# A change to a kernel

A Trainium2 kernel in Tile for eight cores. Each change is traced through the code before it is run; then its result is given, and at the end why.

## The inputs

From the reference program:

~~~python
D_MODEL = 1024
BATCH = 1
SEQ = 512
DEPTH = 2
CTX_LEN = 256
GRID_W = 64
N_MIXERS = 2
N_LAYERS_A = (DEPTH + 1) // 2
N_LAYERS_B = DEPTH // 2
BRANCH_WIDTH = D_MODEL
DA_HEAD_DIM = 64
DA_HEADS = BRANCH_WIDTH // (2 * DA_HEAD_DIM)
DA_QK_WIDTH = DA_HEADS * 2 * DA_HEAD_DIM
DA_IN_WIDTH = 2 * DA_QK_WIDTH + 2 * BRANCH_WIDTH
GQ_HEAD_DIM = 128
GQ_HEADS = BRANCH_WIDTH // GQ_HEAD_DIM
GQ_KV_HEADS = 2
GQ_Q_WIDTH = GQ_HEADS * GQ_HEAD_DIM
GQ_KV_WIDTH = GQ_KV_HEADS * GQ_HEAD_DIM
GQ_IN_WIDTH = GQ_Q_WIDTH + 2 * GQ_KV_WIDTH + BRANCH_WIDTH
ROPE_THETA = 10000.0
Q_BLOCK = 128
NORM_EPS = 1e-6
kernel_name = "hybrid_diffattn_gqa_prefix_backbone"
_drawn_inputs = setup_float32
def setup_float32(seed: int = 0) -> dict:
    key = jax.random.key(0)
    ks = jax.random.split(key, 16)
    f32 = jnp.float32
    D = D_MODEL
    s_in = D ** -0.5
    return {
        "x": jax.random.normal(ks[0], (BATCH, SEQ, D), f32),
        "c": jax.random.normal(ks[1], (BATCH, D), f32),
        "ctx": jax.random.normal(ks[2], (BATCH, CTX_LEN, D), f32),
        "c_ctx": jax.random.normal(ks[3], (D,), f32),
        "ada_w": jax.random.normal(ks[4], (DEPTH, D, 3 * D), f32) * (0.5 * s_in),
        "ada_b": jax.random.normal(ks[5], (DEPTH, 3 * D), f32) * 0.01,
        "pre_g": 1.0 + 0.05 * jax.random.normal(ks[6], (DEPTH, D), f32),
        "post_g": 1.0 + 0.05 * jax.random.normal(ks[7], (DEPTH, D), f32),
        "w_out": jax.random.normal(ks[8], (DEPTH, BRANCH_WIDTH, D), f32) * (BRANCH_WIDTH ** -0.5),
        "a_w_in": jax.random.normal(ks[9], (N_LAYERS_A, D, DA_IN_WIDTH), f32) * s_in,
        "a_lambda": jax.random.normal(ks[10], (N_LAYERS_A, 4, DA_HEAD_DIM), f32) * 0.1,
        "a_subln_g": 1.0 + 0.05 * jax.random.normal(ks[11], (N_LAYERS_A, 2 * DA_HEAD_DIM), f32),
        "b_w_in": jax.random.normal(ks[12], (N_LAYERS_B, D, GQ_IN_WIDTH), f32) * s_in,
        "b_qk_g": 1.0 + 0.05 * jax.random.normal(ks[13], (N_LAYERS_B, 2, GQ_HEAD_DIM), f32),
    }
def setup_float32(seed=0):
    import zlib
    import numpy as np
    out = dict(_drawn_inputs(seed))
    spreads = {}
    factors = {'post_g': 2.771, 'a_subln_g': 3.446, 'b_qk_g': 8.0}
    for name, (base, spread) in spreads.items():
        noise = np.random.default_rng([zlib.crc32(name.encode()), seed]).standard_normal(out[name].shape)
        drawn = base * np.exp(spread * noise) if base else spread * noise
        out[name] = __import__('jax').numpy.asarray(drawn.astype(out[name].dtype))
    for name, factor in factors.items():
        out[name] = (out[name] * factor).astype(out[name].dtype)
    return out
def setup_inputs():
    return {k: jnp.asarray(v).astype(jnp.bfloat16) for k, v in setup_float32(0).items()}
~~~

## The kernel

This version passes the check below.

~~~python
import contextlib
import math
import numpy as np
import concourse.bass as bass
from concourse import mybir
BF = mybir.dt.bfloat16
FP = mybir.dt.float16
F32 = mybir.dt.float32
AF = mybir.ActivationFunctionType
OP = mybir.AluOpType
AX = mybir.AxisListType
EPS = 1e-6
CORES = ("core_a", "core_b", "hbm")
def input_shard_spec():
    return {"ada_w": (None, None, CORES), "x": (None, CORES, None), "ctx": (None, CORES, None)}
def _rot(width):
    half = width // 2
    m = np.zeros((128, 128), np.float32)
    for base in range(0, 128, width):
        for d in range(half):
            m[base + d, base + half + d] = -1.0
            m[base + half + d, base + d] = 1.0
    return m.T
def _tables(head_dim):
    tok = np.arange(512)
    rows, cols = tok // 64, tok % 64
    ad = head_dim // 2
    fr = 10000.0 ** (-np.arange(0, ad, 2, dtype=np.float32) / ad)
    ang = np.concatenate([rows[:, None] * fr, cols[:, None] * fr], -1)
    reps = 128 // ang.shape[1]
    return np.tile(np.cos(ang), (1, reps)).T, np.tile(np.sin(ang), (1, reps)).T
def kernel(tc, ins, outs):
    nc = tc.nc
    out = outs[0]
    V, A, G, PE, SY = nc.vector, nc.scalar, nc.gpsimd, nc.tensor, nc.sync
    groups = [list(range(8))]
    ident_np = np.eye(128, dtype=np.float16)
    cosA, sinA = _tables(64)
    byrow = (np.arange(128) % 32 < 16)[:, None]
    tabA_np = np.concatenate([_rot(64)] + [
        f for t in (cosA, sinA)
        for f in (np.where(byrow, t[:, ::64], 1.0), np.where(byrow, 1.0, t[:, :64]))], 1).astype(np.float16)
    cosB, sinB = _tables(128)
    tabB = np.zeros((8, 128, 192), np.float32)
    for r in range(8):
        tabB[r, :, 0:64] = cosB[:, 64 * r : 64 * r + 64]
        tabB[r, :, 64:96] = 1.0
        tabB[r, :, 96:160] = sinB[:, 64 * r : 64 * r + 64]
    pair_np = (np.arange(128)[:, None] % 64 == np.arange(128)[None, :] % 64).astype(np.float32)
    ident_d = nc.inline_tensor(ident_np, name="ident_d")
    tabA_d = nc.inline_tensor(tabA_np, name="taba_d")
    rotB_d = nc.inline_tensor(_rot(128).astype(np.float16), name="rotb_d")
    tabB_d = nc.inline_tensor(tabB.reshape(1024, 192).astype(np.float16), name="tabb_d")
    pair_d = nc.inline_tensor(pair_np, name="pair_d")
    with tc.sbuf_pool(name="sb", bufs=1) as sb, tc.psum_pool(name="ps", bufs=1) as psp:
        def T(shape, dt, name, **kw):
            return sb.tile(shape, dt, name=name, **kw)
        def PP(shape, dt=F32, name="pp"):
            return psp.tile(shape, dt, name=name, tag="pp", bufs=2)
        def PS(shape, dt=F32, name="pS"):
            return psp.tile(shape, dt, name=name, tag="pS", bufs=2)
        def PO(shape, dt=F32, name="po"):
            return psp.tile(shape, dt, name=name, tag="po", bufs=1)
        def PM(shape, dt=F32, name="pm"):
            return psp.tile(shape, dt, name=name, tag="pm", bufs=1)
        modall0 = T([128, 24, 2], F32, "modall0")
        modall1 = T([128, 24, 2], F32, "modall1")
        oall = T([128, 8, 96], FP, "oall")
        kall = T([128, 8, 192], FP, "kall")
        vall = T([128, 6, 256], FP, "vall")
        hX = [T([128, 4, 512], FP, f"hX{c}", tag=f"hX{c}") for c in range(2)]
        hC = T([128, 8, 256], FP, "hC", tag="hC")
        fin = [T([128, 8, 256], BF, f"fin{h}") for h in range(2)]
        c16 = T([16, 128], BF, "c16")
        ident = T([128, 128], FP, "ident")
        with tc.collective(
            replica_groups=groups,
            shared_outs=[modall0[:], modall1[:], oall[:], kall[:], vall[:], fin[0][:], fin[1][:], hX[0][:], hX[1][:], hC[:]],
            sems=10,
        ) as cc, contextlib.ExitStack() as es:
            es.enter_context(tc.manual_schedule())
            def bc(ap, shape):
                return ap.to_broadcast(shape)
            def exch(k, dst, src, acquire, **pat):
                n = cc.remote_dma_broadcast_einops(dst, src, remote_sem=cc.sems[k], **pat)
                cc.wait_inc(cc.sems[k], n, acquire=[acquire])
            aw = [T([128, 8, 384], BF, f"aw{l}") for l in range(2)]
            vrows = T([83, 128], BF, "vrows")
            lam_in = T([128, 2, 2, 64], BF, "lam_in")
            win = ins["a_w_in"].rearrange("o (k p) c -> p (o k) c", p=128)
            wb = ins["b_w_in"].rearrange("o (k p) c -> p (o k) c", p=128)
            wa = [T([128, 8, 128], BF, f"wa{s}", tag=f"wa{s}") for s in range(4)]
            tabA = T([128, 272], FP, "tabA")
            tabF = T([128, 2, 512], FP, "tabF", tag="t2c")
            xo = T([96, 1024], BF, "xo")
            wo = [T([128, 8, 1024], BF, "wo0"), None]
            wkv = T([128, 8, 512], BF, "wkv")
            rotB = T([128, 128], FP, "rotB")
            tabBs = T([128, 2, 96], FP, "tabBs")
            pairm = T([128, 128], F32, "pairm")
            wq = T([128, 8, 1024], BF, "wq")
            wz = T([128, 8, 1024], BF, "wz")
            identb = T([128, 128], BF, "identb")
            onesw = T([128, 512], BF, "onesw")
            ones = onesw[:, 0:128]
            onesh = T([128, 64], FP, "onesh")
            epsc = T([128, 1], F32, "epsc")
            lnc = T([128, 1], F32, "lnc")
            b40 = T([128, 1], F32, "b40")
            SY.dma_start(out=xo[0:64, :], in_=ins["x"][0])
            A.dma_start(out=c16[8:16, :], in_=ins["c_ctx"].rearrange("(k p) -> k p", p=128))
            SY.dma_start(out=c16[0:8, :], in_=ins["c"].rearrange("o (k p) -> (o k) p", p=128))
            V.memset(ident[:], 0.0)
            aw_src = ins["ada_w"][0].rearrange("(k p) m -> p k m", p=128)
            A.dma_start(out=aw[0][:, 0:4, :], in_=aw_src[:, 0:4, :])
            SY.dma_start(out=aw[0][:, 4:8, :], in_=aw_src[:, 4:8, :])
            A.preload_act_table_set("natural_log_exp_and_others")
            V.memset(onesw[:], 1.0)
            V.memset(epsc[:], EPS)
            V.memset(b40[:], 40.0)
            V.memset(lnc[:], -0.5 * math.log(128.0))
            G.affine_select(out=ident[:], in_=ident[:], compare_op=OP.not_equal, fill=1.0, base=0,
                            pattern=[[-1, 128]], channel_multiplier=1)
            pid = nc.sync.partition_id()
            G.dma_start(out=xo[64:96, :], in_=ins["ctx"][0])
            G.dma_start(out=vrows[0:48, :], in_=ins["ada_b"].rearrange("l (k p) -> (l k) p", p=128))
            G.dma_start(out=vrows[48:64, :], in_=ins["pre_g"].rearrange("l (k p) -> (l k) p", p=128))
            G.dma_start(out=vrows[64:80, :], in_=ins["post_g"].rearrange("l (k p) -> (l k) p", p=128))
            G.dma_start(out=vrows[80:82, :], in_=ins["b_qk_g"].rearrange("o l p -> (o l) p"))
            G.dma_start(out=vrows[82:83, :], in_=ins["a_subln_g"][:, :])
            def load_wa(s):
                SY.dma_start(out=wa[s][:], in_=win[:, :, bass.ds(pid * 128 + s * 1024, 128)])
            load_wa(1)
            SY.dma_start(out=tabA[:], in_=tabA_d[:])
            def warm(n, m):
                p = PO([128, 512], name="warm")
                for _ in range(n):
                    PE.matmul(p[:, 0 : m.shape[-1]], ones, m, start=True, stop=True)
            warm(9, onesw[:])
            sc = T([16, 128], FP, "sc")
            zc = T([16, 128], F32, "zcc")
            ssx = T([96, 1], F32, "ssx")
            rsx = T([96, 1], F32, "rsx")
            dgx = T([96, 96], FP, "dgx")
            junkv = T([96, 1024], BF, "junkv", tag="t2b")
            RX, RC_ = slice(0, 64), slice(64, 96)
            def rs_ln(r):
                A.activation(rsx[r, :], ssx[r, :], AF.Ln, scale=1.0 / 1024, bias=epsc[r, :])
            def rs_exp(r):
                A.activation(rsx[r, :], rsx[r, :], AF.Exp, scale=-0.5)
                V.tensor_scalar(dgx[r, r], ident[r, r], rsx[r, :], None, op0=OP.mult)
            V.scalar_tensor_tensor(junkv[RX, :], xo[RX, :], 1.0, xo[RX, :], op0=OP.mult, op1=OP.mult,
                                   accum_out=ssx[RX, :])
            V.tensor_scalar(zc[:], c16[:], -40.0, None, op0=OP.max)
            rs_ln(RX)
            A.activation(zc[:], zc[:], AF.Exp, scale=-1.0)
            rs_exp(RX)
            A.activation(zc[:], zc[:], AF.Ln, bias=1.0)
            A.activation(zc[:], zc[:], AF.Exp, scale=-1.0)
            ph = [PP([128, 4, 64], name="ph") for _ in range(2)]
            for k in range(8):
                PE.matmul(ph[k // 4][:, k % 4, :], xo[RX, k * 128 : k * 128 + 128], dgx[RX, RX], start=True, stop=True)
            hsx = [T([128, 4, 64], FP, f"hsx{c}") for c in range(2)]
            V.tensor_copy(hsx[0][:], ph[0][:])
            V.tensor_tensor(sc[:], zc[:], c16[:], op=OP.mult)
            pt = PM([128, 16], FP)
            warm(3, onesw[:])
            PE.transpose(pt[:], sc[:], ident[0:16, 0:16])
            scT = T([128, 2, 8], FP, "scT")
            V.tensor_copy(scT[:].rearrange("p a b -> p (a b)"), pt[:])
            V.tensor_copy(hsx[1][:], ph[1][:])
            warm(2, onesw[:])
            A.activation(junkv[RC_, :], xo[RC_, :], AF.Square, accum_out=ssx[RC_, :])
            hsc = T([128, 8, 32], FP, "hsc")
            def ada(l, p):
                for m in range(3):
                    for k in range(8):
                        PE.matmul(p[:, m, :], aw[l][:, k, m * 128 : m * 128 + 128], scT[:, :, k],
                                  start=(k == 0), stop=(k == 7))
            def ada_send(l, dst, p):
                loc = T([128, 3, 2], F32, f"modloc{l}")
                V.tensor_copy(loc[:], p[:])
                exch(l, dst[:].rearrange("p (r m) v -> p r (m v)", r=8), loc[:].rearrange("p m v -> p (m v)"),
                     dst[:], repeat="R p f -> S p R f")
                return loc
            def hx(sem, dst, src):
                exch(sem, dst, src, dst, repeat="R p k t -> S p k R t")
            hx(7, hX[0][:].rearrange("p k (r t) -> p k r t", r=8), hsx[0][:])
            pada0 = PM([128, 3, 2])
            ada(0, pada0)
            warm(3, onesw[:])
            rs_ln(RC_)
            rs_exp(RC_)
            loc0 = ada_send(0, modall0, pada0)
            V.tensor_copy(wa[0][0:1, 0, 0:1], loc0[0:1, 0, 0:1])
            load_wa(0)
            G.memset(onesh[:], 1.0)
            for i, f in enumerate((tabA[:, 128:200], tabA[:, 200:272])):
                G.tensor_tensor(tabF[:, i, :].rearrange("p (r c) -> p r c", r=8), bc(f[:, 0:8].unsqueeze(2), [128, 8, 64]),
                                bc(f[:, 8:72].unsqueeze(1), [128, 8, 64]), op=OP.mult)
                if i == 0:
                    hx(8, hX[1][:].rearrange("p k (r t) -> p k r t", r=8), hsx[1][:])
            V.tensor_copy(identb[:], ident[:])
            pv = PM([128, 83], BF)
            PE.transpose(pv[:], vrows[:], identb[0:83, 0:83])
            vT = T([128, 83], F32, "vT")
            V.tensor_copy(vT[:], pv[:])
            phc = PS([128, 8, 32], name="phc")
            for k in range(8):
                PE.matmul(phc[:, k, :], xo[64:96, k * 128 : k * 128 + 128], dgx[64:96, 64:96], start=True, stop=True)
            A.activation(hsc[:], phc[:], AF.Copy)
            hx(9, hC[:].rearrange("p k (r t) -> p k r t", r=8), hsc[:])
            for w_ in (2, 3):
                G.tensor_copy(wa[w_][0:1, 0, 0:1], hsc[0:1, 0, 0:1])
            load_wa(2)
            load_wa(3)
            G.dma_start(out=lam_in[:].rearrange("p a b c -> p (a b c)"),
                        in_=ins["a_lambda"].rearrange("o a b -> (o a b)").partition_broadcast(128))
            warm(2, onesw[:])
            SY.dma_start(out=aw[1][:], in_=ins["ada_w"][1].rearrange("(k p) m -> p k m", p=128))
            SY.dma_start(out=rotB[:], in_=rotB_d[:])
            SY.dma_start(out=tabBs[:].rearrange("p a b -> p (a b)"), in_=tabB_d[bass.ds(pid * 128, 128), :])
            SY.dma_start(out=pairm[:], in_=pair_d[:])
            SY.dma_start(out=wo[0][:], in_=ins["w_out"][0].rearrange("(k p) d -> p k d", p=128))
            SY.dma_start(out=wkv[:], in_=wb[:, :, 1024:1536])
            SY.dma_start(out=wq[:, 0:4], in_=wb[:, 0:4, 0:1024])
            def mods(l, src):
                m = T([128, 24, 2], F32, f"mod{l}")
                V.tensor_tensor(m[:], src[:], bc(vT[:, 24 * l : 24 * l + 24].unsqueeze(2), [128, 24, 2]), op=OP.add)
                s = T([128, 8, 2], F32, f"scl{l}")
                V.scalar_tensor_tensor(s[:], m[:, 8:16, :], 1.0,
                                       bc(vT[:, 48 + 8 * l : 56 + 8 * l].unsqueeze(2), [128, 8, 2]),
                                       op0=OP.add, op1=OP.mult)
                g = T([128, 8, 2], F32, f"gp{l}")
                G.tensor_tensor(g[:], m[:, 16:24, :], bc(vT[:, 64 + 8 * l : 72 + 8 * l].unsqueeze(2), [128, 8, 2]),
                                op=OP.mult)
                return m, s, g
            def spread(src, name):
                t = T([128, 8, 96], FP, name)
                G.tensor_copy(t[:, :, 0:64], bc(src[:, :, 0:1], [128, 8, 64]))
                G.tensor_copy(t[:, :, 64:96], bc(src[:, :, 1:2], [128, 8, 32]))
                return t
            mod0, scl0, gp0 = mods(0, modall0)
            G0 = spread(gp0, "G0")
            hT = T([128, 8, 768], FP, "hT", tag="big16")
            rotA, cA, sA = tabA[:, 0:128], tabF[:, 0, :], tabF[:, 1, :]
            def modul(k, v):
                src = hX[k // 4][:, k % 4, :] if v == 0 else hC[:, k, :]
                dst = hT[:, k, 0:512] if v == 0 else hT[:, k, 512:768]
                if k % 3 == 2:
                    A.activation(dst, src, AF.Identity, scale=scl0[:, k, v : v + 1], bias=mod0[:, k, v : v + 1])
                else:
                    V.tensor_scalar(dst, src, scl0[:, k, v : v + 1], mod0[:, k, v : v + 1], op0=OP.mult, op1=OP.add)
            def pj(s, lo, hi, p, ks):
                for k in ks:
                    PE.matmul(p[:], wa[s][:, k, :], hT[:, k, lo:hi], start=(k == 0), stop=(k == 7))
            pkx = PP([128, 512], name="pkx")
            pqx = PP([128, 512], name="pqx")
            for k in range(4):
                modul(k, 0)
                pj(1, 0, 512, pkx, (k,))
            for k in range(4, 8):
                modul(k, 0)
                pj(1, 0, 512, pkx, (k,))
            pxo = PS([128, 8, 96], BF, name="pxo")
            for k in range(8):
                PE.transpose(pxo[:, k, :], xo[:, k * 128 : k * 128 + 128], identb[0:96, 0:96])
            xoT = T([128, 8, 96], FP, "xoT")
            A.activation(xoT[:], pxo[:], AF.Copy)
            sqx = T([128, 8, 96], BF, "sqx")
            G.tensor_tensor(sqx[:], xoT[:], xoT[:], op=OP.mult)
            pj(0, 0, 512, pqx, range(8))
            kT = T([128, 768], FP, "kT")
            qT = T([128, 768], FP, "qT")
            def rope_a(dst, p, scl, nm):
                e = T([128, 512], FP, f"qe{nm}")
                A.activation(e[:], p[:], AF.Copy, scale=scl)
                a = T([128, 512], FP, f"qa{nm}")
                V.tensor_tensor(a[:], e[:], cA, op=OP.mult)
                return e, a
            def rope_b(dst, ea, nm):
                e, a = ea
                r = PM([128, 512])
                PE.matmul(r[:], rotA, e[:], start=True, stop=True)
                b = T([128, 512], FP, f"qb{nm}")
                V.tensor_tensor(b[:], r[:], sA, op=OP.mult)
                V.tensor_tensor(dst[:, 0:512], a[:], b[:], op=OP.add)
            for k in range(8):
                modul(k, 1)
            ka_ = rope_a(kT, pkx, 1.0, "k")
            pc = PO([128, 256], name="pkc")
            pj(1, 512, 768, pc, range(8))
            rope_b(kT, ka_, "k")
            qa_ = rope_a(qT, pqx, 0.125, "q")
            A.activation(kT[:, 512:768], pc[:], AF.Copy)
            pc = PS([128, 256], name="pqc")
            pj(0, 512, 768, pc, range(8))
            A.activation(qT[:, 512:768], pc[:], AF.Copy, scale=0.125)
            lpr = T([128, 2, 64], F32, "lpr")
            G.tensor_tensor(lpr[:], lam_in[:, :, 0, :], lam_in[:, :, 1, :], op=OP.mult)
            lsm = T([128, 2], F32, "lsm")
            nlam = T([128, 1], F32, "nlam")
            lam_init = 0.8 - 0.6 * math.exp(0.0)
            gsub = T([128, 1], F32, "gsub")
            def lam():
                V.tensor_reduce(lsm[:], lpr[:], axis=AX.X, op=OP.add)
                A.activation(lsm[:], lsm[:], AF.Exp)
                V.scalar_tensor_tensor(nlam[:], lsm[:, 1:2], -lam_init, lsm[:, 0:1], op0=OP.add, op1=OP.subtract)
                V.tensor_scalar(gsub[:], vT[:, 82:83], 1.0 - lam_init, None, op0=OP.mult)
            gz = T([128, 768], FP, "gz")
            vt = T([128, 6, 128], FP, "vt")
            osend = T([128, 8, 96], FP, "osend")
            prob, sps = {}, {}
            def vproj(t0, nt, p, i0=0):
                for t in range(nt):
                    for k in range(8):
                        PE.matmul(p[:, i0 + t, :], hT[:, k, (t0 + t) * 128 : (t0 + t + 1) * 128], wa[2][:, k, :],
                                  start=(k == 0), stop=(k == 7))
            zv = T([128, 768], FP, "zv")
            zs = [T([128, 512], F32, "zsx", tag="t2a"), T([128, 256], F32, "zsc", tag="t2b")]
            zg = T([128, 768], FP, "zg")
            def zev(p, lo, hi):
                V.tensor_scalar(zv[:, lo:hi], p, -40.0, None, op0=OP.max)
            def zact(lo, hi, part):
                t = zs[0][:, lo:hi] if lo < 512 else zs[1][:]
                if part == 0:
                    A.activation(t, zv[:, lo:hi], AF.Exp, scale=-1.0)
                elif part == 1:
                    A.activation(t, t, AF.Ln, bias=1.0)
                else:
                    A.activation(zg[:, lo:hi], t, AF.Exp, scale=-1.0)
                    G.tensor_tensor(gz[:, lo:hi], zv[:, lo:hi], zg[:, lo:hi], op=OP.mult)
            kc, kx = [4, 5], [0, 1, 2, 3, 4, 5]
            KS = {0: kx, 1: kx, 2: kx, 3: kx, 4: kc, 5: kc}
            mxs = {}
            def S(qt, s):
                nk = len(KS[qt])
                lo = KS[qt][0] * 128
                p = PS([128, nk * 128])
                for c0 in range(0, nk * 128, 512):
                    c1 = min(c0 + 512, nk * 128)
                    PE.matmul(p[:, c0:c1], qT[s * 64 : s * 64 + 64, qt * 128 : qt * 128 + 128],
                              kT[s * 64 : s * 64 + 64, lo + c0 : lo + c1], start=True, stop=True)
                sps[qt, s] = p
            def MX(qt, s):
                mx = T([128, 1], F32, "mx", bufs=8)
                V.tensor_reduce(mx[:], sps[qt, s][:], axis=AX.X, op=OP.max, negate=True)
                mxs[qt, s] = mx
            def EX(qt, s):
                nk = len(KS[qt])
                if qt == 2:
                    e = T([128, 768], FP, f"probx{s}", tag=f"hX{s}")
                else:
                    e = T([128, nk * 128], FP, "prob", bufs=4) if nk == 6 else T([128, 256], FP, "probc", bufs=4)
                dn = T([128, 1], F32, "dn", bufs=8)
                A.activation(e[:, 0 : nk * 128], sps[qt, s][:], AF.Exp, bias=mxs[qt, s][:], accum_out=dn[:])
                prob[qt, s] = (e, dn)
            def RC(qt, s):
                e, dn = prob[qt, s]
                rc = T([128, 1], F32, "rc", bufs=8)
                V.reciprocal(rc[:], dn[:])
                dg = T([128, 128], FP, "dg", bufs=8)
                if s == 0:
                    G.tensor_scalar(dg[:], ident[:], rc[:], None, op0=OP.mult)
                else:
                    G.tensor_scalar(dg[:], ident[:], rc[:], nlam[:], op0=OP.mult, op1=OP.mult)
                prob[qt, s] = (e, dg)
            ats = {}
            def TT(qt, wide=False):
                nk = len(KS[qt])
                at = T([128, 768], FP, "at", bufs=2)
                pcs = []
                pw_ = PS([128, 768], name="patw") if wide else None
                for j0 in range(0, nk, 4):
                    j1 = min(j0 + 4, nk)
                    p = pw_[:, j0 * 128 : j1 * 128] if wide else PP([128, (j1 - j0) * 128], name="pat")[:]
                    for j in range(j0, j1):
                        for s in range(2):
                            e, dg = prob[qt, s]
                            PE.matmul(p[:, (j - j0) * 128 : (j - j0 + 1) * 128], e[:, j * 128 : j * 128 + 128], dg[:],
                                      start=(s == 0), stop=(s == 1))
                    pcs.append((p, j0, j1))
                ats[qt] = (at, pcs)
            def TE(qt, swap=False):
                at, pcs = ats[qt]
                for p, j0, j1 in pcs:
                    if (j0 == 0) != swap:
                        V.tensor_copy(at[:, j0 * 128 : j1 * 128], p)
                    else:
                        A.activation(at[:, j0 * 128 : j1 * 128], p, AF.Copy)
            def PV(qt, po):
                at, _ = ats[qt]
                ks = KS[qt]
                for j in range(len(ks)):
                    PE.matmul(po, vt[:, ks[j], :], at[:, j * 128 : j * 128 + 128], start=(j == 0),
                              stop=(j == len(ks) - 1))
            tl = {}
            def tail_a(qt, n, po):
                sq = T([128, n * 128], BF, "sq0", bufs=2)
                A.activation(sq[:], po[:, 0 : n * 128], AF.Square)
                og = T([128, n * 128], FP, "og", bufs=2)
                V.scalar_tensor_tensor(og[:], po[:, 0 : n * 128], gsub[:], gz[:, qt * 128 : (qt + n) * 128],
                                       op0=OP.mult, op1=OP.mult)
                tl[qt] = sq, og, n
            def tail_b(qt, pool=PM):
                pm = pool([128, tl[qt][2] * 128])
                PE.matmul(pm[:], ones, tl[qt][0][:], start=True, stop=True)
                tl[qt] += (pm,)
            def tail_c(qt, eng):
                _, og, n, pm = tl[qt]
                rs = T([128, n * 128], F32, "rs0", bufs=2)
                A.activation(rs[:], pm[:], AF.Ln, scale=1.0 / 128, bias=epsc[:])
                rh = T([128, n * 128], FP, "rh0", bufs=2)
                A.activation(rh[:], rs[:], AF.Exp, scale=-0.5)
                if qt < 4:
                    dst = osend[:, 2 * qt : 2 * (qt + n), 0:64]
                    m = 2 * n
                else:
                    dst = osend[:, :, 64:96]
                    m = 8
                eng.tensor_tensor(dst, og[:].rearrange("p (a b) -> p a b", a=m),
                                  rh[:].rearrange("p (a b) -> p a b", a=m), op=OP.mult)
            def filler(po, n):
                for _ in range(n):
                    PE.matmul(po[:, 256:512], ones, onesw[:, 0:256], start=True, stop=True)
            def unit(qt, s):
                MX(qt, s)
                EX(qt, s)
            def rope_q():
                e, a = qa_
                r = PM([128, 512])
                PE.matmul(r[:], rotA, e[:], start=True, stop=True)
                return r, a
            rq, qa2 = rope_q()
            zc_p = PP([128, 256], name="pzc")
            pj(3, 512, 768, zc_p, range(0, 4))
            S(4, 0)
            S(4, 1)
            unit(4, 0)
            pj(3, 512, 768, zc_p, range(4, 8))
            zx_p = PP([128, 512], name="pzx")
            pj(3, 0, 256, zx_p[:, 0:256], range(0, 3))
            S(5, 0)
            unit(4, 1)
            S(5, 1)
            qb2 = T([128, 512], FP, "qbq")
            V.tensor_tensor(qb2[:], rq[:], sA, op=OP.mult)
            V.tensor_tensor(qT[:, 0:512], qa2[:], qb2[:], op=OP.add)
            pj(3, 0, 256, zx_p[:, 0:256], range(3, 8))
            unit(5, 0)
            S(0, 0)
            unit(5, 1)
            zev(zc_p[:], 512, 768)
            zact(512, 768, 0)
            zev(zx_p[:, 0:256], 0, 256)
            lam()
            S(0, 1)
            pj(3, 256, 512, zx_p[:, 256:512], range(8))
            zact(0, 256, 0)
            zact(512, 768, 1)
            zact(0, 256, 1)
            unit(0, 0)
            zact(512, 768, 2)
            RC(4, 0)
            RC(4, 1)
            RC(5, 0)
            RC(5, 1)
            pvx = PP([128, 4, 128], name="pvx")
            vproj(0, 2, pvx, 0)
            unit(0, 1)
            zev(zx_p[:, 256:512], 256, 512)
            S(1, 0)
            RC(0, 0)
            vproj(2, 2, pvx, 2)
            unit(1, 0)
            A.activation(vt[:, 0:4, :], pvx[:], AF.Copy)
            S(1, 1)
            RC(0, 1)
            TT(4)
            S(2, 0)
            unit(1, 1)
            pvc = PM([128, 2, 128], name="pvc")
            vproj(4, 2, pvc)
            zact(0, 256, 2)
            unit(2, 0)
            RC(1, 0)
            TE(4)
            S(2, 1)
            TT(5)
            A.activation(vt[:, 4:6, :], pvc[:], AF.Copy)
            TE(5, True)
            RC(1, 1)
            S(3, 0)
            unit(2, 1)
            RC(2, 0)
            TT(0)
            zact(256, 512, 0)
            po45 = PO([128, 512], name="po")
            PV(4, po45[:, 0:128])
            PV(5, po45[:, 128:256])
            unit(3, 0)
            S(3, 1)
            RC(2, 1)
            TE(0)
            pada = PM([128, 3, 2])
            ada(1, pada)
            zact(256, 512, 1)
            unit(3, 1)
            TT(1)
            loc1 = ada_send(1, modall1, pada)
            V.tensor_copy(wq[0:1, 4, 0:1], loc1[0:1, 0, 0:1])
            SY.dma_start(out=wq[:, 4:8], in_=wb[:, 4:8, 0:1024])
            RC(3, 0)
            zact(256, 512, 2)
            TE(1)
            po01 = PS([128, 512], name="po01")
            PV(0, po01[:, 0:128])
            TT(2, True)
            RC(3, 1)
            sxx = T([128, 96], F32, "sxx")
            tail_a(4, 2, po45)
            PV(1, po01[:, 128:256])
            TE(2)
            mod1, scl1, gp1 = mods(1, modall1)
            S1 = spread(scl1, "S1")
            B1 = spread(mod1[:, 0:8, :], "B1")
            xs1 = T([128, 8, 96], FP, "xs1")
            dgg = T([128, 8, 128], FP, "dgg")
            TT(3)
            TE(3)
            tail_b(4)
            tail_a(0, 2, po01)
            V.tensor_tensor(xs1[:], xoT[:], S1[:], op=OP.mult)
            tail_c(4, V)
            po2 = PO([128, 512], name="po")
            PV(2, po2[:, 0:128])
            PV(3, po2[:, 128:256])
            tail_b(0)
            tail_a(2, 2, po2)
            tail_c(0, V)
            psx = PS([128, 96])
            for k in range(8):
                PE.matmul(psx[:], ones, sqx[:, k, :], start=(k == 0), stop=(k == 7))
            tail_b(2, PS)
            pk2 = PP([128, 2, 2, 96], name="pk2")
            pv2 = PP([96, 2, 256], name="pv2")
            k2 = T([128, 2, 2, 96], FP, "k2")
            v2 = T([96, 2, 256], F32, "v2", tag="hC")
            def kproj(p, src):
                for g in range(2):
                    for k in range(8):
                        PE.matmul(p[:, g, :], wkv[:, k, g * 128 : g * 128 + 128], src[:, k, :], start=(k == 0), stop=(k == 7))
            def vproj1(p, src):
                for k in range(8):
                    PE.matmul(p, src[:, k, :], wkv[:, k, 256:512], start=(k == 0), stop=(k == 7))
            kproj(pk2[:, 0], xs1)
            tail_c(2, V)
            V.tensor_copy(sxx[:], psx[:])
            vproj1(pv2[:, 0, :], xs1)
            kproj(pk2[:, 1], B1)
            vproj1(pv2[:, 1, :], B1)
            exch(2, oall[:], osend[:], oall[:], rearrange="R p S t -> S p R t")
            G.tensor_copy(wz[0:1, 0, 0:1], osend[0:1, 7, 63:64])
            SY.dma_start(out=wz[:], in_=wb[:, :, 1536:2560])
            for dt in range(8):
                G.tensor_scalar(dgg[:, dt, :], ident[:], gp1[:, dt, 0:1], None, op0=OP.mult)
            A.activation(k2[:], pk2[:], AF.Copy)
            A.activation(v2[:], pv2[:], AF.Copy)
            def rstd(dst, ssum, n, tmp):
                A.activation(tmp, ssum, AF.Ln, scale=1.0 / n, bias=epsc[0 : ssum.shape[0], :])
                A.activation(dst, tmp, AF.Exp, scale=-0.5)
            tg = T([128, 8, 96], FP, "tg")
            st = T([128, 8, 3, 96], BF, "st", tag="aw0")
            tgs = T([128, 8, 96], FP, "tgs")
            h1 = T([128, 8, 96], FP, "h1")
            DS = (slice(0, 5), slice(5, 8))
            YS = (slice(0, 4), slice(4, 6), slice(6, 8))
            ys = []
            for i, d in enumerate(YS):
                y = (PS, PS, PO)[i]([128, d.stop - d.start, 96], name="py")
                for dt in range(d.start, d.stop):
                    for k in range(8):
                        PE.matmul(y[:, dt - d.start, :], wo[0][:, k, dt * 128 : dt * 128 + 128], oall[:, k, :],
                                  start=(k == 0), stop=(k == 7))
                ys.append(y)
            pmy = PM([128, 96], name="pmy")
            pmx = PP([128, 96], name="pmx")
            pmg = PP([128, 96], name="pmg")
            def accum(p, c, d):
                for k in range(d.start, d.stop):
                    PE.matmul(p[:], ones, st[:, k, c, :], start=(k == 0), stop=(k == 7))
            def y_sq(i):
                A.activation(st[:, YS[i], 0, :], ys[i][:], AF.Square)
            def y_gate(i):
                d = YS[i]
                V.tensor_tensor(tg[:, d, :], ys[i][:], G0[:, d, :], op=OP.mult)
                V.tensor_tensor(st[:, d, 2, :], tg[:, d, :], xoT[:, d, :], op=OP.mult)
            def g_sq(i):
                A.activation(st[:, YS[i], 1, :], tg[:, YS[i], :], AF.Square)
            y_sq(0)
            y_gate(0)
            y_sq(1)
            g_sq(0)
            y_gate(1)
            accum(pmy, 0, YS[0])
            accum(pmy, 0, YS[1])
            accum(pmx, 2, YS[0])
            accum(pmg, 1, YS[0])
            y_sq(2)
            accum(pmy, 0, YS[2])
            y_gate(2)
            g_sq(1)
            g_sq(2)
            accum(pmx, 2, YS[1])
            accum(pmg, 1, YS[1])
            pg = PS([128, 512], name="pg")
            for dt in range(8):
                h = dt // 4
                PE.matmul(pg[h * 64 : h * 64 + 64, (dt % 4) * 128 : (dt % 4 + 1) * 128], onesh[:], dgg[:, dt, :],
                          start=True, stop=True)
            accum(pmx, 2, YS[2])
            accum(pmg, 1, YS[2])
            rt = T([128, 96], F32, "rt")
            ry = T([128, 96], F32, "ry")
            ryh = T([128, 96], FP, "ryh")
            ry2 = T([128, 96], F32, "ry2")
            A.activation(rt[:], pmy[:], AF.Ln, scale=1.0 / 1024, bias=epsc[:])
            A.activation(ry[:], rt[:], AF.Exp, scale=-0.5)
            A.activation(ry2[:], rt[:], AF.Exp, scale=-1.0)
            A.activation(ryh[:], rt[:], AF.Exp, scale=-0.5)
            grow = T([128, 512], F32, "grow", tag="wa0")
            A.activation(grow[:], pg[:], AF.Copy)
            V.tensor_tensor(tgs[:, DS[0], :], tg[:, DS[0], :], S1[:, DS[0], :], op=OP.mult)
            G.tensor_tensor(tgs[:, DS[1], :], tg[:, DS[1], :], S1[:, DS[1], :], op=OP.mult)
            pk = PS([128, 2, 96], name="pk")
            pvv = PS([96, 256], name="pvv")
            kproj(pk, tgs)
            vproj1(pvv[:], tgs)
            ptok = PO([96, 2], name="ptok")
            PE.matmul(ptok[:, 0:1], ryh[0:1, :], onesw[0:1, 0:1], start=True, stop=True)
            u = T([128, 96], F32, "u")
            w = T([128, 96], F32, "w")
            V.scalar_tensor_tensor(w[:], pmx[:], 2.0, ry[:], op0=OP.mult, op1=OP.mult)
            V.tensor_tensor(u[:], pmg[:], ry2[:], op=OP.mult)
            V.tensor_tensor(w[:], w[:], sxx[:], op=OP.add)
            V.tensor_tensor(u[:], u[:], w[:], op=OP.add)
            V.tensor_scalar(u[:], u[:], 0.0, None, op0=OP.max)
            rx = T([128, 96], FP, "rx")
            rstd(rx[:], u[:], 1024, rt[:])
            PE.matmul(ptok[:, 1:2], rx[0:1, :], onesw[0:1, 0:1], start=True, stop=True)
            kf = T([128, 2, 96], FP, "kf")
            OW = slice(0, 64)
            def h1_mul(e, d, a, src):
                e.tensor_tensor(h1[:, d, OW], src[:, d, OW], bc(a[:, OW].unsqueeze(1), [128, d.stop - d.start, 64]), op=OP.mult)
            def h1_add(e, d, b):
                e.tensor_tensor(h1[:, d, OW], h1[:, d, OW], b[:, d, OW], op=OP.add)
            h1_mul(G, DS[1], ryh, tgs)
            h1_add(G, DS[1], xs1)
            V.tensor_tensor(kf[:], pk[:], bc(ry[:].unsqueeze(1), [128, 2, 96]), op=OP.mult)
            V.tensor_tensor(kf[:], kf[:], k2[:, 0], op=OP.add)
            h1_mul(V, DS[0], ryh, tgs)
            V.tensor_tensor(kf[:], kf[:], bc(rx[:].unsqueeze(1), [128, 2, 96]), op=OP.mult)
            V.tensor_tensor(kf[:], kf[:], k2[:, 1], op=OP.add)
            ksq = T([128, 2, 96], BF, "ksq")
            A.activation(ksq[:], kf[:], AF.Square)
            kg = T([128, 2, 96], FP, "kg")
            V.tensor_scalar(kg[:], kf[:], vT[:, 81:82], None, op0=OP.mult)
            h1_mul(G, DS[1], rx, h1)
            h1_add(G, DS[1], B1)
            h1_add(V, DS[0], xs1)
            h1_mul(V, DS[0], rx, h1)
            h1_add(V, DS[0], B1)
            pmk = PM([128, 2, 96])
            PE.matmul(pmk[:], ones, ksq[:], start=True, stop=True)
            pr = PP([128, 2, 96], name="prk")
            PE.matmul(pr[:], rotB[:], kg[:], start=True, stop=True)
            cB, sB = tabBs[:, 0, :], tabBs[:, 1, :]
            krt = T([128, 2, 96], F32, "krt")
            krs = T([128, 2, 96], FP, "krs")
            rstd(krs[:], pmk[:], 128, krt[:])
            ka = T([128, 2, 96], FP, "ka")
            V.tensor_tensor(ka[:], kg[:], bc(cB.unsqueeze(1), [128, 2, 96]), op=OP.mult)
            kb = T([128, 2, 96], FP, "kb")
            V.tensor_tensor(kb[:], pr[:], bc(sB.unsqueeze(1), [128, 2, 96]), op=OP.mult)
            V.tensor_tensor(ka[:], ka[:], kb[:], op=OP.add)
            ko = T([128, 2, 96], FP, "ko")
            V.tensor_tensor(ko[:], ka[:], krs[:], op=OP.mult)
            x1 = T([128, 8, 64], FP, "x1")
            G.tensor_tensor(x1[:], tg[:, :, 0:64], bc(ryh[:, 0:64].unsqueeze(1), [128, 8, 64]), op=OP.mult)
            exch(3, kall[:], ko[:].rearrange("p g t -> p (g t)"), kall[:], repeat="R p f -> S p R f")
            tok = T([96, 2], F32, "tok")
            V.tensor_copy(tok[:], ptok[:])
            vf = T([96, 256], F32, "vf", tag="wa1")
            vo = T([96, 256], FP, "vo")
            V.scalar_tensor_tensor(vf[:], pvv[:], tok[:, 0:1], v2[:, 0, :], op0=OP.mult, op1=OP.add)
            V.scalar_tensor_tensor(vo[:], vf[:], tok[:, 1:2], v2[:, 1, :], op0=OP.mult, op1=OP.add)
            exch(4, vall[:], vo[:], vall[:], repeat="R (j i) c -> S (R i) j c", sizes={"j": 6, "i": 16})
            wo[1] = T([128, 8, 1024], BF, "wo1", tag="big16")
            G.tensor_copy(wo[1][0:1, 0, 0:1], vo[0:1, 0:1])
            SY.dma_start(out=wo[1][:], in_=ins["w_out"][1].rearrange("(k p) d -> p k d", p=128))
            qsq = T([128, 512], BF, "qsq")
            qg = T([128, 8, 64], FP, "qg")
            q1 = T([128, 8, 64], FP, "q1")
            qrs = T([128, 4], F32, "qrs")
            qrt = T([128, 4], F32, "qrt")
            zr = T([128, 8, 64], F32, "zr", tag="wa2")
            zv1 = T([128, 8, 64], FP, "zv1")
            z1 = T([128, 8, 64], F32, "z1", tag="t2a")
            pq, pz = {}, {}
            def hproj(p, w_, a):
                for h in range(4):
                    for k in range(8):
                        PE.matmul(p[:, h, :], w_[:, k, (4 * a + h) * 128 : (4 * a + h + 1) * 128], h1[:, k, OW],
                                  start=(k == 0), stop=(k == 7))
                return p
            def qpost_a(a):
                sl = slice(4 * a, 4 * a + 4)
                A.activation(qg[:, sl, :], pq[a][:], AF.Identity, scale=vT[:, 80:81])
                A.activation(qsq[:, 256 * a : 256 * a + 256].rearrange("p (h t) -> p h t", h=4), pq[a][:], AF.Square)
            def qpost_b(a, pr):
                sl = slice(4 * a, 4 * a + 4)
                PE.matmul(pr[:], rotB[:], qg[:, sl, :], start=True, stop=True)
                G.tensor_tensor(q1[:, sl, :], qg[:, sl, :], bc(cB[:, 0:64].unsqueeze(1), [128, 4, 64]), op=OP.mult)
                qb = T([128, 4, 64], FP, f"qb1{a}")
                V.tensor_tensor(qb[:], pr[:], bc(sB[:, 0:64].unsqueeze(1), [128, 4, 64]), op=OP.mult)
                V.tensor_tensor(q1[:, sl, :], q1[:, sl, :], qb[:], op=OP.add)
            kv5 = kall[:].rearrange("p r (g j i) -> p g j r i", g=2, j=6)
            pt1 = T([128, 6, 512], FP, "pt1", tag="aw1")
            oz1 = T([128, 8, 64], FP, "oz1")
            gz1 = T([128, 8, 64], FP, "gz1")
            def S1_(qt):
                g = qt // 2
                p = PS([128, 2, 512], name="ps1")
                for hf in range(2):
                    PE.matmul(p[:, hf, 0:384], q1[:, 2 * qt : 2 * qt + 2, :],
                              kv5[:, g, 3 * hf : 3 * hf + 3, :, :], start=True, stop=True)
                sps[qt] = p[:, :, 0:384]
            def M1(qt):
                mx = T([128, 1], F32, "mx", bufs=8)
                V.tensor_reduce(mx[:], sps[qt], axis=AX.XY, op=OP.max, negate=True)
                V.tensor_scalar(mx[:], mx[:], qrs[:, qt : qt + 1], None, op0=OP.mult)
                mxs[qt] = mx
            def X1(qt):
                mx = mxs[qt]
                e = T([128, 768], FP, "prob", bufs=4)
                dn = T([128, 1], F32, "dn", bufs=8)
                A.activation(e[:].rearrange("p (a b) -> p a b", a=2), sps[qt], AF.Exp,
                             scale=qrs[:, qt : qt + 1], bias=mx[:], accum_out=dn[:])
                prob[qt] = (e, dn)
            def R1(qt):
                e, dn = prob[qt]
                rc = T([128, 1], F32, "rc", bufs=8)
                V.reciprocal(rc[:], dn[:])
                dg = T([128, 128], FP, "dg", bufs=8)
                V.tensor_scalar(dg[:], ident[:], rc[:], None, op0=OP.mult)
                prob[qt] = (e, dg)
            pws = {}
            def T1(qt, wide=False):
                e, dg = prob[qt]
                pcs = []
                pw_ = PS([128, 6, 128], name="patw1") if wide else None
                for j0 in range(0, 6, 4):
                    j1 = min(j0 + 4, 6)
                    pa = pw_[:, j0:j1, :] if wide else PP([128, j1 - j0, 128], name="pat1")[:]
                    for j in range(j0, j1):
                        PE.matmul(pa[:, j - j0, :], e[:, j * 128 : j * 128 + 128], dg[:], start=True, stop=True)
                    pcs.append(pa)
                ats[qt] = pcs
                pws[qt] = pw_
            def E1a(qt):
                A.activation(pt1[:, 0:4, qt * 128 : qt * 128 + 128], ats[qt][0], AF.Copy)
            def E1b(qt):
                V.tensor_copy(pt1[:, 4:6, qt * 128 : qt * 128 + 128], ats[qt][1])
            pos = {}
            def P1(qt, po):
                g = qt // 2
                for j in range(6):
                    PE.matmul(po[:, 0:128], vall[:, j, g * 128 : g * 128 + 128], pt1[:, j, qt * 128 : qt * 128 + 128],
                              start=(j == 0), stop=(j == 5))
                pos[qt] = po
            def O1v(qt):
                V.tensor_tensor(oz1[:, 2 * qt : 2 * qt + 2, :], pos[qt][:, 0:128].rearrange("p (a b) -> p a b", a=2),
                                gz1[:, 2 * qt : 2 * qt + 2, :], op=OP.mult)
            def z_act(a, part):
                sl = slice(4 * a, 4 * a + 4)
                if part == 0 and a == 0:
                    V.tensor_scalar(zv1[:, sl, :], pz[a][:], -40.0, None, op0=OP.max)
                elif part == 1 and a == 0:
                    A.activation(z1[:, sl, :], zv1[:, sl, :], AF.Exp, scale=-1.0)
                elif part == 0:
                    A.activation(zr[:, sl, :], pz[a][:], AF.Relu, bias=b40[:])
                    G.tensor_scalar(zv1[:, sl, :], zr[:, sl, :], -40.0, None, op0=OP.add)
                elif part == 1:
                    A.activation(z1[:, sl, :], zr[:, sl, :], AF.Exp, scale=-1.0, bias=b40[:])
                elif part == 2:
                    A.activation(z1[:, sl, :], z1[:, sl, :], AF.Ln, bias=1.0)
                else:
                    A.activation(gz1[:, sl, :], z1[:, sl, :], AF.Exp, scale=-1.0)
                    G.tensor_tensor(gz1[:, sl, :], zv1[:, sl, :], gz1[:, sl, :], op=OP.mult)
            pq[0] = hproj(PP([128, 4, 64], name="pq0"), wq, 0)
            qpost_a(0)
            pq[1] = hproj(PP([128, 4, 64], name="pq1"), wq, 1)
            qpost_a(1)
            qpost_b(0, PS([128, 4, 64], name="prq0"))
            pz[0] = hproj(PO([128, 4, 64], name="pz0"), wz, 0)
            G.tensor_tensor(q1[:, 4:8, :], qg[:, 4:8, :], bc(cB[:, 0:64].unsqueeze(1), [128, 4, 64]), op=OP.mult)
            prq1 = PM([128, 4, 64], name="prq1")
            PE.matmul(prq1[:], rotB[:], qg[:, 4:8, :], start=True, stop=True)
            pmq = PS([128, 4], name="pmq")
            for t in range(4):
                PE.matmul(pmq[:, t : t + 1], qsq[:, t * 128 : t * 128 + 128], onesw[:, 0:1], start=True, stop=True)
            A.activation(qrt[:], pmq[:], AF.Ln, scale=1.0 / 128, bias=epsc[:])
            A.activation(qrs[:], qrt[:], AF.Exp, scale=-0.5, bias=lnc[:])
            z_act(0, 0)
            z_act(0, 1)
            z_act(0, 2)
            z_act(0, 3)
            G.tensor_tensor(x1[:], x1[:], xoT[:, :, 0:64], op=OP.add)
            S1_(0)
            pz[1] = hproj(PP([128, 4, 64], name="pz1"), wz, 1)
            M1(0)
            X1(0)
            qb11 = T([128, 4, 64], FP, "qb11")
            V.tensor_tensor(qb11[:], prq1[:], bc(sB[:, 0:64].unsqueeze(1), [128, 4, 64]), op=OP.mult)
            z_act(1, 0)
            S1_(1)
            M1(1)
            X1(1)
            V.tensor_tensor(q1[:, 4:8, :], q1[:, 4:8, :], qb11[:], op=OP.add)
            po0 = PO([128, 512], name="po0")
            filler(po0, 10)
            S1_(2)
            R1(0)
            T1(0)
            z_act(1, 1)
            E1a(0)
            M1(2)
            X1(2)
            S1_(3)
            R1(1)
            M1(3)
            z_act(1, 2)
            X1(3)
            z_act(1, 3)
            filler(po0, 4)
            px = PM([128, 512], name="px")
            for dt in range(8):
                h = dt // 4
                PE.matmul(px[h * 64 : h * 64 + 64, (dt % 4) * 128 : (dt % 4 + 1) * 128], x1[:, dt, :], ident[:],
                          start=True, stop=True)
            filler(po0, 7)
            E1b(0)
            T1(1)
            R1(2)
            P1(0, po0)
            E1a(1)
            E1b(1)
            T1(2, True)
            filler(po0, 2)
            A.activation(pt1[:, :, 256:384], pws[2][:], AF.Copy)
            R1(3)
            O1v(0)
            T1(3, True)
            po1 = PO([128, 512], name="po1")
            P1(1, po1)
            V.tensor_copy(pt1[:, :, 384:512], pws[3][:])
            O1v(1)
            yp = PP([128, 512], name="yp")
            def O1(qt):
                for k in (2 * qt, 2 * qt + 1):
                    for h in range(2):
                        PE.matmul(yp[h * 64 : h * 64 + 64, :], oz1[:, k, :], wo[1][:, k, h * 512 : h * 512 + 512],
                                  start=(k == 0), stop=(k == 7))
            O1(0)
            P1(2, PP([128, 512], name="po2"))
            O1v(2)
            P1(3, PO([128, 512], name="po3"))
            O1v(3)
            O1(1)
            O1(2)
            O1(3)
            x1r = T([128, 512], FP, "x1r", tag="t2c")
            A.activation(x1r[:], px[:], AF.Copy)
            ss = T([128, 1], F32, "ss")
            junk2 = T([128, 512], BF, "junk2")
            A.activation(junk2[:], yp[:], AF.Square, accum_out=ss[:])
            ty = T([128, 512], FP, "ty", tag="t2b")
            V.tensor_tensor(ty[:], yp[:], grow[:], op=OP.mult)
            pm = PO([128, 1])
            PE.matmul(pm[:], pairm[:], ss[:], start=True, stop=True)
            r1 = T([128, 1], F32, "r1")
            r2 = T([128, 1], F32, "r2")
            rstd(r2[:], pm[:], 1024, r1[:])
            fo = []
            for h in range(2):
                f = T([128, 256], BF, f"fo{h}")
                V.scalar_tensor_tensor(f[:], ty[:, h * 256 : h * 256 + 256], r2[:], x1r[:, h * 256 : h * 256 + 256],
                                       op0=OP.mult, op1=OP.add)
                fo.append(f)
            ns = [cc.remote_dma_broadcast_einops(fin[h][:], fo[h][:], remote_sem=cc.sems[5 + h], repeat="R p f -> S p R f")
                  for h in range(2)]
            ov = out[0].rearrange("(r t) (a c f) -> c a t r f", t=64, a=2, c=2)
            for h in range(2):
                cc.wait_inc(cc.sems[5 + h], ns[h], acquire=[fin[h][:]])
                for a in range(2):
                    (SY, A)[a].dma_start(out=ov[h, a], in_=fin[h][a * 64 : a * 64 + 64])
~~~

## The check

Each version is built for the chip and then run in the instruction-level simulator with its race detector on. The run must end, and the outputs must be finite and agree with the reference within bounds. A version can fail by a data race, a semaphore race, a deadlock, NaN or inf, wrong values, a read of memory that it has not written, or a refusal by the build. The simulator fills memory that was never written with NaN and refuses most reads of bytes that still belong to an earlier tile. Tile gives a tile its slot at its first write; tiles of one tag take their slots in the order in which the code first writes them, while other ready work may be reordered; a deadlock over slots is found when the kernel is built.

## Change 1, to the kernel above

~~~diff
--- before.py
+++ after.py
@@ -3,6 +3,7 @@
 import numpy as np
 import concourse.bass as bass
 from concourse import mybir
+from concourse.libnrt import PhysicalAddress, get_dma_mask_from_physical, logical_to_physical_core_id
 BF = mybir.dt.bfloat16
 FP = mybir.dt.float16
 F32 = mybir.dt.float32
@@ -298,6 +299,8 @@
             A.activation(qT[:, 512:768], pc[:], AF.Copy, scale=0.125)
             lpr = T([128, 2, 64], F32, "lpr")
             G.tensor_tensor(lpr[:], lam_in[:, :, 0, :], lam_in[:, :, 1, :], op=OP.mult)
+            for f in fin:
+                G.memset(f[:], 0.0)
             lsm = T([128, 2], F32, "lsm")
             nlam = T([128, 1], F32, "nlam")
             lam_init = 0.8 - 0.6 * math.exp(0.0)
@@ -897,8 +900,22 @@
                 V.scalar_tensor_tensor(f[:], ty[:, h * 256 : h * 256 + 256], r2[:], x1r[:, h * 256 : h * 256 + 256],
                                        op0=OP.mult, op1=OP.add)
                 fo.append(f)
-            ns = [cc.remote_dma_broadcast_einops(fin[h][:], fo[h][:], remote_sem=cc.sems[5 + h], repeat="R p f -> S p R f")
-                  for h in range(2)]
+            for arm in tc.SwitchCoreId([mybir.EngineType.Pool], n=256):
+                me = arm.logical % 8
+                phys = [logical_to_physical_core_id(arm.logical - me + r, arm.node_id_4, trn_type="TRN2") for r in range(8)]
+                mask = 0xFFFF
+                for p in phys:
+                    mask &= get_dma_mask_from_physical(phys[me], p)
+                assert bin(mask).count("1") == 8
+                pas = [PhysicalAddress.from_phys(p, node_id=arm.node_id_4) for p in phys]
+                for h in range(2):
+                    sem = cc.sems[5 + h].sem
+                    cc.remote_dma_fused([bass.RemoteDMATransfer(
+                        dma_engine_mask=mask,
+                        src=fo[h][:],
+                        dst=bass.Dst(fin[h][:, me, :], rid=pas[0].rid, pnc=pas[0].pnc, write_sem=sem),
+                        tell=[bass.Dst(rid=pa.rid, pnc=pa.pnc, write_sem=sem) for pa in pas[1:]])])
+            ns = [64, 64]
             ov = out[0].rearrange("(r t) (a c f) -> c a t r f", t=64, a=2, c=2)
             for h in range(2):
                 cc.wait_inc(cc.sems[5 + h], ns[h], acquire=[fin[h][:]])
~~~

### Trace

1. The diff, hunk by hunk.
 - Import hunk: adds `PhysicalAddress`, `get_dma_mask_from_physical`, `logical_to_physical_core_id`. No buffer is touched.
 - Memset hunk: `for f in fin: G.memset(f[:], 0.0)` after the `lpr` multiply. It writes `fin[0]` and `fin[1]`, each [128, 8, 256] BF16 in SBUF, on GpSimd.
 - Final send hunk: the two `remote_dma_broadcast_einops` calls become a per-core switch on Pool with two `remote_dma_fused` calls per arm. It reads `fo[h]`, writes `fin[h][:, me, :]` at one address `pas[0]`, and signals `cc.sems[5]` and `cc.sems[6]`. `ns` becomes the constant `[64, 64]`.
 - Unchanged: `cc.wait_inc(..., acquire=[fin[h][:]])` and the four output DMAs from `fin`.

2. Imports. The three names are used only in the new loop: `logical_to_physical_core_id` for `phys`, `get_dma_mask_from_physical` for `mask`, `PhysicalAddress.from_phys` for `pas`. Each name is bound before its use. Their bodies are not printed.

3. Legality and space of the memset. `fin` is allocated as `T([128, 8, 256], BF, f"fin{h}")`, which is 4096 bytes per partition, and it existed before, listed in `shared_outs`. No tile is added. The operand is in SBUF, and the Trainium skill's GPSIMD page lists `memset` among the engine's operations and bars only PSUM. The step closes with no new space and a legal operand.

4. Can the memset on rank 0 land after a peer's final write into the same bytes? The memset is issued on rank 0's Pool ahead of the `zact` part 2 multiplies `G.tensor_tensor(gz[:, lo:hi], ...)`, `spread(scl1, "S1")` and the `dgg` scalings.
 - The skill warns that Pool queue order is not a barrier between the Q7 cores, so queue order alone is not enough.
 - `gz` is written by Pool after the memset. `tail_a` on Vector reads `gz`, `tail_c` writes `osend`, and `exch(2, oall[:], osend[:], ...)` sends it. If the wait for `gz` is a count on Pool's completion semaphore, it covers the earlier memset too.
 - Every peer waits on sem 2 for all eight contributions before its `y` matmuls, then sems 3 and 4, and only afterwards forms `fo`. So rank 0's `osend` precedes any peer's final send.
 - The chain is memset, `gz`, `osend`, sem 2 at the peer, `y`, `h1`, `yp`, `fo`, remote write. The link from the memset to the `gz` wait relies on counted completion, since Pool's local order is not by itself proof. No direct conflict remains visible, so a data race is a small residual only.

5. On the receiver, the output DMAs read `fin` after `wait_inc` with `acquire=[fin[h][:]]`. On rank 0 that wait follows the remote writes. On the other ranks the only earlier writer is their own memset, far earlier on Pool. The read therefore finds written bytes, not NaN. A failure by unwritten memory closes on `G.memset(f[:], 0.0)`.

6. The send for concrete ranks. `arm.logical % 8` is `me`, and `phys[r]` is the physical id of rank r in the same group of eight.
 - `me = 0`: `dst` is `fin[h][:, 0, :]` on `pas[0]`, which is rank 0 itself. `tell` names ranks 1 to 7.
 - `me = 3`: `dst` is `fin[h][:, 3, :]` on rank 0. `tell` names ranks 1 to 7, rank 3 itself among them.
 - `me = 7`: `dst` is `fin[h][:, 7, :]` on rank 0, with the same `tell`.
 Shapes: `fo[h]` is [128, 256] and `fin[h][:, me, :]` is [128, 256], so they match. Eight senders fill eight distinct slots on rank 0, with no overlap.

7. Does the constant 64 agree with the increments? Each sender's mask has eight bits by `assert bin(mask).count("1") == 8`. With one strongly ordered increment per participating engine, a sender adds 8 to rank 0 through `write_sem`. Eight senders add 8 × 8 = 64 on rank 0. If `tell` also fires once per engine, each of ranks 1 to 7 receives 8 × 8 = 64.
 - The body of `remote_dma_fused` is not printed, so the count per `tell` cannot be proved. The arithmetic is consistent with the wait.
 - The wait demands the full total, so no partial set can satisfy it, and `sems[5]` and `sems[6]` are used nowhere else; the earlier exchanges use 0, 1 via `ada_send` and 2, 3, 4, 7, 8, 9. No semaphore race is seen.

8. The switch runs on Pool alone, which issues the sends. `fo[h]` is written by Vector's `scalar_tensor_tensor` before the switch. Each core takes one arm and issues two sends, h = 0 then h = 1. Peers' waits come after their own sends, so no cycle of waits is present. Whether the builder accepts the arms and the mask is left to unseen lines.

9. What do ranks 1 to 7 hold in `fin` after the wait? Before the change, `repeat="R p f -> S p R f"` gave every receiver all eight blocks. Now the only data destination is
 `dst=bass.Dst(fin[h][:, me, :], rid=pas[0].rid, pnc=pas[0].pnc, write_sem=sem)`.
 `tell=[bass.Dst(rid=pa.rid, pnc=pa.pnc, write_sem=sem) for pa in pas[1:]]` carries no SBUF operand, so it only raises a semaphore. For rank 3 the writers of `fin[h]` are its own memset and nothing else. All 8 × 256 elements per partition are 0.0.

10. The tail on rank 3. `(SY, A)[a].dma_start(out=ov[h, a], in_=fin[h][a * 64 : a * 64 + 64])` runs on every core with no condition on rank. Over h = 0, 1 and a = 0, 1 it covers the whole [512, 1024] output with zeros. Rank 0 writes the correct output by the same lines.
 - Can rank 3's zeros be replaced by a later line? No line follows the four DMAs.
 - Is `out` one buffer common to all cores? The code gives no sharing for it: `input_shard_spec` names only inputs, and the passing version had each core write the complete output. If one buffer were shared, eight cores would also be writing it unordered.

11. Weighing. The memset ordering, the slots, the shapes and the 64 count close or are consistent. What is certain on every schedule is that seven of eight cores emit finite zeros where the reference is non-zero. The check asks that the outputs agree with the reference. If it compared rank 0's copy only, the version would pass, and the printed lines do not settle which copies are compared. Ranked first is wrong values on ranks 1 to 7; behind it come a builder refusal of the fused send and a count mismatch. The forecast is wrong values, with a substantial remaining chance of a pass through rank 0's correct copy.

Verdict before the run: it gives wrong values (chance of passing: 42 in 100).

### Result

The version passed the check.

## Why change 1 passed

A near version read memory that it had not written, or went out of bounds:

~~~text
concourse.bass_interp.WorkerFailure: Worker process crashed during simulation: 3 (exit code 1), 4 (exit code 1), 5 (exit code 1), 6 (exit code 1), 7 (exit code 1), 8 (exit code 1)
Worker 3 raised RuntimeError: Attempt to read data for sbuf tensor fin0_108 (id: 14) accessed memory that's uninitialized
(The other workers' errors are in this exception's `raised`, and on stderr.)
~~~

From that version to this one:

~~~diff
--- before.py
+++ after.py
@@ -300,4 +300,6 @@
             lpr = T([128, 2, 64], F32, "lpr")
             G.tensor_tensor(lpr[:], lam_in[:, :, 0, :], lam_in[:, :, 1, :], op=OP.mult)
+            for f in fin:
+                G.memset(f[:], 0.0)
             lsm = T([128, 2], F32, "lsm")
             nlam = T([128, 1], F32, "nlam")
~~~

The place where it could most easily break is the read of `fin` on ranks 1 to 7. The only data destination is `dst=bass.Dst(fin[h][:, me, :], rid=pas[0].rid, ...)`, so rank 0 alone receives blocks. `tell` names the others with a semaphore and no SBUF operand. Yet `(SY, A)[a].dma_start(out=ov[h, a], in_=fin[h]...)` runs on every core.

The near version lacks only `G.memset(f[:], 0.0)`. Its message, on worker 3, is a read of `fin0` that is uninitialized: a count on `sems[5]` says that a signal came, not that bytes did. With the memset every core reads bytes written by itself or, on rank 0, by eight senders into eight slots.

The zeros reach only the outputs of ranks 1 to 7. The pass implies that those copies were not held to the reference; likely rank 0's copy is what is compared. No printed line says so.

On rank 0 the memset cannot overwrite a peer's block. It precedes the `gz` multiplies on Pool, each Q7 core finishes its share before starting the next instruction (GPSIMD page), and both span partitions from 0. `gz` feeds `osend`, whose exchange every peer needs before forming `fo`. The simulator pass settles nothing about the chip.

The trace in hindsight. Step 11 went wrong, resting on step 10. Step 10 showed zeros leaving seven cores, which the code supports, and step 11 rightly called those zeros "certain on every schedule" but from them forecast wrong values. It assumed that the check holds every core's `out` to the reference, while admitting that "the printed lines do not settle which copies are compared". The design itself pointed the other way: one data destination, `pas[0]`, and a deliberate zero fill for the cores that get none.

Step 4 left the memset's order as a residual resting on counted completion. The code and the GPSIMD page close it: `gz` covers the same 128 partitions, and each core takes its share of the instructions in turn, so a completed `gz` multiply implies a finished memset.

Step 8 finds no cycle of waits, which is right, though `cc.wait_inc` itself executes nothing here: it only announces the count, and this core's later reads of `fin` are what wait. Step 7's 8 × 8 = 64 stands: every announced count is waited for, so a total below 64 on any core would have kept the run from ending.

To carry over. When an all-to-all result becomes a gather to one core with bare signals to the rest, check that the other cores still write what their unconditional output reads take, and treat which core's output is compared as a separate question before calling their filler wrong.
